# A change to a kernel

A Trainium2 kernel in raw Bass. Each change is traced through the code before it is run; then its result is given, and at the end why.

## The inputs

From the reference program:

~~~python
D_MODEL = 1024
BATCH = 1
SEQ = 512
DEPTH = 2
BRANCH_W = D_MODEL // 2
N_BRANCHES = 3
POOL_WINDOWS = (2, 4, 8, 16)
POOL_GROUPS = 4
POOL_GROUP_W = BRANCH_W // POOL_GROUPS
RET_HEADS = 4
RET_HEAD_DIM = BRANCH_W // RET_HEADS
RET_CHUNK = 128
ROPE_BASE = 10000.0
RWKV_HEAD_DIM = 64
RWKV_HEADS = BRANCH_W // RWKV_HEAD_DIM
RWKV_W_LORA = 64
RWKV_A_LORA = 64
RWKV_SHIFT_W = 3 * BRANCH_W + RWKV_W_LORA + RWKV_A_LORA
IN_SPLIT_SIZES = (BRANCH_W, BRANCH_W, BRANCH_W, BRANCH_W, BRANCH_W, BRANCH_W,
                  RWKV_SHIFT_W, BRANCH_W, N_BRANCHES * D_MODEL)
D_IN = sum(IN_SPLIT_SIZES)
NORM_EPS = 1e-6
RET_NORM_EPS = 1e-5
RWKV_NORM_EPS = 64e-5
D_MIX = D_MODEL
HEAD_DIM = 64
D_SC = D_MIX // 4
D_ATT = D_MIX // 2
D_CC = D_MIX // 4
N_Q_HEADS = D_ATT // HEAD_DIM
N_KV_HEADS = 2
GQA_GROUP = N_Q_HEADS // N_KV_HEADS
SC_WIDTH = 3
CC_WIDTH = 31
WINDOW = 128
BLOCK = 128
ROPE_THETA = 10000.0
D_FF = 2816
LN_EPS = 1e-5
ALPHA = (2.0 * DEPTH) ** 0.25
def setup_inputs(seed=0):
    out = dict(first_inputs(seed))
    for name, value in second_inputs(seed + 1).items():
        if name != "x":
            out[name + "_2"] = value
    return out
def setup_inputs(seed=0):
    import zlib
    import numpy as np
    out = dict(_drawn_inputs(seed))
    spreads = {}
    factors = {'b_ada': 4.332,
     'pool_scale': 3.501,
     'ret_norm_g': 6.714,
     'rwkv_w2': 7.247,
     'rwkv_a0': 7.234,
     'rwkv_k_k': 4.161,
     'rwkv_k_a': 4.036,
     'rwkv_ln_w': 6.194,
     'rwkv_ln_b': 40.415,
     'attn_sink_2': 8.0,
     'cc_conv_b_2': 8.0,
     'cc_ln_g_2': 8.0,
     'cc_ln_b_2': 8.0}
    for name, (base, spread) in spreads.items():
        noise = np.random.default_rng([zlib.crc32(name.encode()), seed]).standard_normal(out[name].shape)
        drawn = base * np.exp(spread * noise) if base else spread * noise
        out[name] = __import__('jax').numpy.asarray(drawn.astype(out[name].dtype))
    for name, factor in factors.items():
        out[name] = (out[name] * factor).astype(out[name].dtype)
    return out
~~~

## The kernel

This version passes the check below. Parts that the changes do not touch are left out, as marked.

~~~python
from contextlib import ExitStack
import itertools
import numpy as np
import concourse.bass as bass
from concourse import mybir
F32 = mybir.dt.float32
FR = mybir.dt.float32r
I32 = mybir.dt.int32
U32 = mybir.dt.uint32
ALU = mybir.AluOpType
ACT = mybir.ActivationFunctionType
AX = mybir.AxisListType
# ... lines 13 to 26 left out
        self.pieces = []
        self.at = {}
    def add(self, key, name, index, spans):
        self.at[key] = len(self.pieces)
        flat = [(name, index, s, n) for s, n in spans]
        col, room = [], 128
# ... lines 33 to 103 left out
    for n, (name, index, pieces) in enumerate(units):
# ... lines 105 to 111 left out
        at = 0
# ... lines 113 to 116 left out
def t_pieces(col, k0=0, nk=8, groups=1):
    return tuple((k0 + 128 * k, col + 128 * g, 128) for g in range(groups) for k in range(nk))
# ... lines 119 to 128 left out
        assert key not in self.new, key
# ... lines 130 to 141 left out
def mix(main, side, main_steps, side_steps):
    done = n = 0
    for _ in main:
        n += 1
        while done < side_steps and done * main_steps < n * side_steps:
            next(side, None)
            done += 1
    for _ in range(done, side_steps):
        next(side, None)
def drain(gen):
    for _ in gen:
        pass
# ... lines 154 to 162 left out
    for i, _ in enumerate(gen, 1):
# ... lines 164 to 166 left out
    for i, _ in enumerate(main, 1):
# ... lines 168 to 171 left out
class Kernel:
# ... lines 173 to 187 left out
    def alloc(self, ctx, name, width, dt=F32):
        room = -(-width // LINE) * LINE
        return ctx.enter_context(self.nc.sbuf_tensor(name, [128, room], dt))[:, 0:width]
    def col(self, key, j=0):
        c = self.colspec.at[key] + j
        return self.cols[:, c:c + 1]
    def bank(self, key):
        return self.banks[self.bank_of[key]]
# ... lines 196 to 203 left out
    def memory(self):
# ... lines 205 to 228 left out
        self.tmp = [a(f"tmp{i}", 512) for i in range(2)]
        self.banks = [ctx.enter_context(nc.psum_tensor(f"bank{i}", [128, 512], F32)) for i in range(8)]
# ... lines 231 to 237 left out
        self.em, self.st, self.hs = b("em", 64), b("st", 256), b("hs", 12)
        self.SP, self.YN = b("SP", 256), b("YN", 256)
        self.KH = b("KH", 2048)
# ... lines 241 to 247 left out
        self.oh, self.ol = b("oh", 2048, FR), b("ol", 2048, FR)
# ... lines 249 to 256 left out
        self.qr, self.kr, self.sw = b("qr", 512, c=cw), b("kr", 512, c=cw), b("sw", 512, c=cw)
# ... lines 258 to 261 left out
        self.sg2, self.ogs = b("sg2", 4096, c=cw), b("ogs", 2048, c=cw)
# ... lines 263 to 268 left out
        self.bc = d("bc", 2048)
# ... lines 270 to 296 left out
HALF = lambda x, j: x[:, j * 512:(j + 1) * 512]
# ... lines 298 to 302 left out
SIDE = (337, 321)
# ... lines 304 to 306 left out
class Lane:
# ... lines 308 to 315 left out
    def up(self, *keys):
        self.n += 1
        for key in keys:
            self.k.marks.put(key, self.name, self.n)
        return self.k.sem(self.name), 1
# ... lines 321 to 326 left out
    def wait_ge(self, *keys):
        if self.serial:
            self.reach(self.name, self.n)
        for key in keys:
            self.reach(*self.k.marks.of(key))
    def wait_raw(self, n):
        self.reach(f"raw{n % RAW}", 16 * (n // RAW + 1))
    def at(self, name):
        self.mark((name, self.name))
# ... lines 336 to 358 left out
        for _ in range(16):
# ... lines 360 to 370 left out
    def steps(self, n=8, mid=None):
        i = self.take()
        for s in range(n):
            if self.paced and s in self.at_steps and self.room():
                self.one()
            if s == n - 1:
                self.spend(i)
            yield
            if mid and s == n // 2 - 1:
                mid()
    def along(self, *ops):
        ops = itertools.chain(*ops)
        for _ in self.steps():
            next(ops, None)
            yield
        drain(ops)
    def now(self, n=8):
        drain(self.steps(n))
    def adas_of(self, l):
        return itertools.chain(self.columns_of(l + 1) if l + 1 < DEPTH else iter(()), self.ada(l, (4, 5)))
    def chunks(self, l):
        for c in range(4):
            for g in range(2):
                yield from self.chunk(l, c, g)
        yield
        yield
        self.tail(l, 3, 1)
        yield
        yield
        yield
        self.tail_end(l, 3, 1)
        yield
    def tail_end(self, l, c, g):
        pass
# ... lines 405 to 408 left out
        for _ in range(n):
# ... lines 410 to 412 left out
        for m, _ in enumerate(itertools.chain(self.conv_units(l), self.out_half(l)), 1):
# ... lines 414 to 419 left out
class TensorE(Lane):
# ... lines 421 to 430 left out
    def bank(self, rota, key):
        slot = rota.take()
        if slot in self.k.slots:
            self.wait_ge(("free", self.k.slots[slot]))
        self.k.slots[slot] = key
        self.k.bank_of[key] = slot
        return self.k.banks[slot]
# ... lines 438 to 447 left out
    def unit(self, name, index, pieces):
        wh, wl, i = self.coming(name, index, pieces)
        self.wait_ge(("hi", i), ("lo", i))
        return wh, wl, i
    def three(self, out, ah, al, bh, bl, first, last):
        e = self.e
        e.matmul(out, ah, bh, start=first, stop=False, skip_group_check=True)
        e.matmul(out, ah, bl, start=False, stop=False, skip_group_check=True)
        return e.matmul(out, al, bh, start=False, stop=last, skip_group_check=True)
    def turn(self, bank, ins, key):
        for j, x in enumerate(ins):
            t = self.e.transpose(bank[:, j * 128:(j + 1) * 128], x, self.k.ident[:, :])
        return t.then_inc(*self.up(key))
    def gemm(self, keys, name, index, col, xh, xl, ready, rota, nk=8, pieces=None):
        wh, wl, i = self.unit(name, index, pieces or t_pieces(col, 0, nk, len(keys)))
        for g, key in enumerate(keys):
            bank = self.bank(rota, key)
            for k in range(nk):
                c = slice((g * nk + k) * 128, (g * nk + k + 1) * 128)
                self.wait_ge(*ready(k))
                t = self.three(bank[:, :], wh[:, c], wl[:, c], HALF(xh, k), HALF(xl, k), k == 0, k == nk - 1)
                if k == nk - 1:
                    t.then_inc(*(self.up(key, ("used", i)) if g == len(keys) - 1 else self.up(key)))
                yield
    def halves(self, keys, name, index, pieces, st):
        k = self.k
        jobs = []
        for key, p in zip(keys, pieces):
            jobs.append((key,) + self.coming(name, index, p) + (self.bank(self.all4, key),))
        for hf in range(2):
            for n, (key, wh, wl, i, bank) in enumerate(jobs):
                self.wait_ge(("hi", i), ("lo", i), ("hh", st, 2 * hf + 1, 1), ("hl", st, 2 * hf + 1, 1))
                for d in range(8):
                    c, x = slice(128 * d, 128 * d + 128), slice(512 * d + 256 * hf, 512 * d + 256 * hf + 256)
                    t = self.three(bank[:, 256 * hf:256 * hf + 256], wh[:, c], wl[:, c], k.hh[:, x], k.hl[:, x], d == 0, d == 7)
                if hf:
                    t.then_inc(*self.up(key, ("used", i)))
                elif n == 2 or n == (1 if st[0] == "A" else 0):
                    self.to_hT_tile(st, 2 + n // 2)
    def tiles(self, keys, name, index, k0s, col, xh, xl, ready, rota, late):
        banks = [self.bank(rota, key) for key in keys]
        nk, held = 2 * len(k0s), []
        for ui, k0 in enumerate(k0s):
# ... lines 491 to 493 left out
            if ui == len(k0s) - 1:
                order = [(h, j, t) for t in range(4) for h in held for j in range(2)]
            else:
                order = [(h, j, t) for h in held for j in range(2) for t in range(4)]
# ... lines 498 to 511 left out
    def to_hT_tile(self, st, t, rota=None):
# ... lines 513 to 539 left out
        bank = self.bank(self.ps, ("xT", d))
# ... lines 541 to 556 left out
    def ada(self, l, blocks):
        k = self.k
        for q in blocks:
            bank = self.bank(self.adas, ("ad", l, q))
            for ui in range(4):
                wh, wl, i = self.unit("w_ada", (l,), n_pieces(256 * ui, 512 * q))
# ... lines 563 to 576 left out
    def rows(self, l):
        k = self.k
        for i in range(4):
            bank = self.bank(self.ps, ("row", l, i))
            self.wait_ge(("dg", l, i), ("ones",))
            self.e.matmul(bank[:, :], k.ones[:, :], k.tmp[i % 2][:, :], start=True, stop=True).then_inc(*self.up(("row", l, i)))
# ... lines 583 to 585 left out
    def layer_a(self, l, nxt):
        k = self.k
        st = ("A", l)
        wa = tuple(x for d in range(8) for x in ((128 * d, 3584, 64), (128 * d, 4672, 64)))
        keys = [("wa", l), ("wr", l, 0), ("pu", l, 0), ("pz", l, 0)]
        pieces = [wa, t_pieces(3072), t_pieces(0), t_pieces(512)]
        if l:
            self.halves(keys, "w_in", (l,), pieces, st)
        else:
            self.first(keys, "w_in", (l,), pieces)
        side = itertools.chain(self.pool(l), self.branch(l, 0, 1))
        mix(self.rwkv(l), whole(side), 37, 18)
# ... lines 598 to 608 stand in the diff
        self.w_out(l, nxt)
    def gate_unit(self, l, n, m):
        yield from self.proj(l, ("bg", l, n, m), 5248 + n * 1024 + m * 128, self.side3 if n else self.pool3)
# ... lines 612 to 626 left out
    def branch(self, l, n, gates):
        k = self.k
        oh, ol = ((k.oh, k.ol), (k.oh, k.ol), (k.oh, k.ol))[n]
        rota = (self.pool3, self.side3, self.all4)[n]
        for m2 in range(4):
            for m in (2 * m2, 2 * m2 + 1):
                if m >= gates:
                    yield from self.gate_unit(l, n, m)
            yield from self.gemm([("by", l, n, 2 * m2 + i) for i in range(2)], "w_branch", (l, n), 256 * m2, oh, ol,
                                 lambda d: (("oh", l, n, d), ("ol", l, n, d)), rota, nk=4)
# ... lines 637 to 645 stand in the diff
        for ui in range(4):
            wh, wl, i = self.unit("w_in", (l,), n_pieces(256 * ui, 2048))
            for j in range(2):
                d = 2 * ui + j
                for t in range(4):
                    x = slice(d * 512 + t * 128, d * 512 + (t + 1) * 128)
                    a = self.three(banks[t][:, :], k.hh[:, x], k.hl[:, x], HALF(wh, j), HALF(wl, j), d == 0, d == 7)
# ... lines 653 to 658 left out
    def retention(self, l):
        k = self.k
        for h in range(5):
            if h < 4:
                yield from self.proj(l, ("rqk", l, h, 0), 1024 + h * 128, self.side3)
            else:
                yield from self.gate_unit(l, 1, 0)
            if h:
                self.retain(l, h - 1)
            if h < 4:
                yield from self.proj(l, ("rqk", l, h, 1), 1536 + h * 128, self.side3)
            else:
                yield from self.gate_unit(l, 1, 1)
            if h:
                bank = self.bank(self.side3, ("rt", l, h - 1))
            for n, _ in enumerate(self.proj(l, ("rg", l, h), 2560 + h * 128, self.side3) if h < 4 else [0]):
                if h and n == 0:
                    self.wait_ge(("rn", l, h - 1))
                    self.turn(bank, [k.onat[:, i * 128:(i + 1) * 128] for i in range(4)], ("rt", l, h - 1))
                if h < 4:
                    yield
            if h < 4:
                for j in range(4):
                    bank = self.bank(self.side3, ("rs", l, h, j))
                    self.wait_ge(("rot", l, h, 0), ("rot", l, h, 1))
                    self.e.matmul(bank[:, 0:512 - 128 * j], k.kr[:, j * 128:(j + 1) * 128], k.qr[:, j * 128:512], start=True,
                                  stop=True).then_inc(*self.up(("rs", l, h, j)))
                    yield
            yield
        self.at(("rd", l))
    def retain(self, l, h):
        k = self.k
        bank = self.bank(self.side3, ("ro", l, h))
# ... lines 692 to 734 left out
        bank = self.bank(self.small3, key)
# ... lines 736 to 744 left out
    def chunk(self, l, c, g):
        k, e = self.k, self.e
        at, last = (l, c, g), (l, c - 1 + g, 1 - g)
        cs = slice(c * 128, (c + 1) * 128)
# ... lines 749 to 751 left out
        left = lambda KB, p, q: KB[q:q + 64, p * 512 + c * 128:p * 512 + (c + 1) * 128]
# ... lines 753 to 761 left out
        for lv, n in LEVELS:
# ... lines 763 to 786 left out
        bank = self.bank(self.ps, ("cW", at))
# ... lines 788 to 795 left out
        bank = self.bank(self.ps, ("cS", at))
# ... lines 797 to 808 left out
        bank = self.bank(self.ps, ("cY", at))
# ... lines 810 to 818 left out
    def grams(self, name, at, lhs, rhs, heads):
        banks = [self.bank(self.ps, (name, at, j)) for j in range(2)]
# ... lines 821 to 828 left out
        bank = self.bank(self.ps, ("cT", (l, c, g)))
# ... lines 830 to 841 left out
        st = (name, l)
# ... lines 843 to 863 left out
        st = ("mix", l)
# ... lines 865 to 880 left out
        for n, _ in enumerate(self.conv_pair(l, 0), 1):
# ... lines 882 to 897 left out
        side = self.beside(l)
# ... lines 899 to 905 left out
        keys = [("pj", st, 1, t) for t in range(4)]
        for n, _ in enumerate(self.tiles(keys, "w_out_2", (l,), OUT_ROWS, 512, k.xh8, k.xl8, lambda d: (), self.last4, 4)):
# ... lines 908 to 911 left out
        k, st = self.k, ("mix", l)
        self.mark(("hlast", ("ffn2", l)))
        units, banks = [], []
# ... lines 915 to 936 left out
        bank = self.bank(self.ps, ("qt", l, t))
# ... lines 938 to 941 left out
        bank = self.bank(self.ps, ("kt", l, a))
# ... lines 943 to 954 left out
        for _ in range(60):
            yield
        bank = self.bank(self.norm1, ("cm", l))
# ... lines 958 to 962 left out
        bank = self.bank(self.norm1, ("cv", l))
# ... lines 964 to 971 left out
        for n, at in enumerate(BLOCKS):
# ... lines 973 to 983 left out
        bank = self.bank(self.rows_rota, ("aot", l, nb))
# ... lines 985 to 999 left out
        at = (l, nb, kvh)
# ... lines 1001 to 1022 left out
class VectorE(Lane):
    at_steps = (2, 6)
    norm_steps = (54, 60, 63, 64, 66, 71)
    def tt(self, o, a, b, op):
        return self.e.tensor_tensor(o, a, b, op)
# ... lines 1028 to 1036 left out
    def lower(self, lo, x, hi, waits, key):
        self.wait_ge(*waits)
        self.tt(lo, x, hi.bitcast(F32), ALU.subtract).then_inc(*self.up(*key))
# ... lines 1040 to 1050 left out
        for _ in range(3):
# ... lines 1052 to 1151 left out
    def rows(self, l):
        k = self.k
        for i in range(4):
            c = 16 + 4 * i if i < 2 else 4 * i - 8
            self.wait_ge(("ident",), *([("row", l, i - 2)] if i > 1 else []))
            self.tt(V4(k.tmp[i % 2]), k.ident[:, :].unsqueeze(1).broadcast_to([128, 4, 128]),
                    k.mod[l][:, c:c + 4].unsqueeze(2).broadcast_to([128, 4, 128]), ALU.mult).then_inc(*self.up(("dg", l, i)))
            yield
    def modulate(self, st, t):
# ... lines 1161 to 1163 left out
        self.stt(xs, k.x_tile(t), k.stat[:, 4 + t:5 + t], k.KH[:, 0:1024], ALU.mult, ALU.mult).then_inc(*self.up())
        self.wait_ge(("rowc", st[1], 3))
        self.tt(xs, xs, k.KH[:, 1024:2048], ALU.add).then_inc(*self.up(("x", st, t)))
    def layer_a(self, l, nxt):
        k = self.k
        st = ("A", l)
        used = self.halves(st) if l else self.first()
        self.wait_ge(*([("xd", t) for t in range(4)] if l else []))
        self.e.memset(k.PP[:, 0:1], 0.0).then_inc(*self.up(("pp0", l)))
        self.give_back(used[:1])
        for i in used[1:]:
            self.spend(i)
        side = itertools.chain(self.pool(l), self.branch(l, 0, 1))
        mix(self.rwkv(l), whole(side), 37, 18)
# ... lines 1178 to 1193 stand in the diff
    def gate_unit(self, l, n, m):
        yield from self.steps()
    def pool(self, l):
# ... lines 1197 to 1199 left out
        for g in range(5):
            if g:
                yield from self.steps()
            if g:
                self.wait_ge(("pd", l, g - 1))
                self.stt(sg, k.bank(("pd", l, g - 1))[:, :], k.col(("pool_scale", l), g - 1), sg, ALU.mult, ALU.mult).then_inc(
# ... lines 1206 to 1228 left out
    def branch(self, l, n, gates):
        left = ()
        for m2 in range(4):
            for m in (2 * m2, 2 * m2 + 1):
                if m >= gates:
                    yield from self.along(left)
                    left = ()
            yield from self.steps()
            left = self.gated(l, n, m2)
            if n != 1:
                drain(left)
        drain(left)
        if n == 2:
            k = self.k
            self.lower(HALF(k.ml, 7), HALF(k.mrg, 7), HALF(k.mh, 7), [("mh", l, 7)], [("ml", l, 7)])
    def gated(self, l, n, m2):
        k = self.k
        for m in (2 * m2, 2 * m2 + 1):
            s = HALF(k.sg2, m) if n == 2 else k.tmp[m % 2][:, :]
            acc = HALF(k.mrg, m)
            y = ("by", l, n, m)
# ... lines 1250 to 1253 left out
            if n:
                self.wait_ge()
                self.tt(acc, acc, s, ALU.add).then_inc(*self.up(("bt", l, n, m)))
                yield
            if n == 2 and m:
                self.lower(HALF(k.ml, m - 1), HALF(k.mrg, m - 1), HALF(k.mh, m - 1), [("mh", l, m - 1)], [("ml", l, m - 1)])
# ... lines 1260 to 1276 stand in the diff
                     *([("rs", l, h - 1, 3)] if h else []))
        self.tt(dst, bank[:, :], k.cosr[:, :], ALU.mult).then_inc(*self.up())
        yield
        self.tt(sw[0:64, :], bank[64:128, :], k.sinr[64:128, :], ALU.mult).then_inc(*self.up())
        yield
        self.tt(sw[64:128, :], bank[0:64, :], k.sinr[0:64, :], ALU.mult).then_inc(*self.up(("free", key)))
        yield
        self.wait_ge()
        self.tt(dst, dst, sw, ALU.add).then_inc(*self.up(("rot", l, h, j)))
# ... lines 1286 to 1288 left out
        for _ in range(4):
# ... lines 1290 to 1300 left out
    def retention(self, l):
        k = self.k
        if l == 0:
            drain(self.spare)
            self.wait_ge(("sin", 1))
            self.ts(k.sinr[:, :], k.sinr[:, :], k.misc[:, 1:2], -1.0, ALU.mult, ALU.mult).then_inc(*self.up(("tab",)))
        for h in range(5):
# ... lines 1308 to 1314 stand in the diff
                drain(self.finish(l, 3))
            if h < 4:
                yield from self.along(self.finish_and_rope(l, h))
                self.wait_ge(("rgs", l, h))
                self.tt(k.sgr[:, :], k.bank(("rg", l, h))[:, :], k.sgr[:, :], ALU.mult).then_inc(
                    *self.up(("rgz", l, h), ("free", ("rg", l, h))))
                for j in range(4):
                    self.wait_ge(("rs", l, h, j), ("gmask",), *([("ro", l, h - 1)] if h else []))
                    self.tt(k.pt[:, TRI[j]:TRI[j] + 128], k.bank(("rs", l, h, j))[:, 0:128], k.gmask[:, 128:256],
                            ALU.mult).then_inc(*self.up(("rp", l, h, j), *([("free", ("rs", l, h, 3))] if j == 3 else [])))
                    yield
            yield
        self.at(("rd", l))
# ... lines 1328 to 1345 left out
    def spread(self, l, h):
        st, ob = self.k.stat, self.k.bank(("ro", l, h))
        for i in range(4):
            self.wait_ge(("ro", l, h))
            self.e.bn_stats(st[:, 16 + 6 * i:22 + 6 * i], ob[:, i * 128:(i + 1) * 128]).then_inc(*self.up())
        yield
        for i in range(4):
            self.wait_ge()
            self.e.bn_aggr(st[:, 2 * i:2 * i + 2], st[:, 16 + 6 * i:22 + 6 * i]).then_inc(
                *self.up(*([("rst", l, h)] if i == 3 else [])))
        yield
    def level(self, l, h):
        k = self.k
        st, ob = k.stat, k.bank(("ro", l, h))
        for i in range(4):
            self.wait_ge(("rr", l, h), *([("rt", l, h - 1)] if h else []))
            self.ts(k.onat[:, i * 128:(i + 1) * 128], ob[:, i * 128:(i + 1) * 128], st[:, 2 * i:2 * i + 1],
                    st[:, 8 + i:9 + i], ALU.subtract, ALU.mult).then_inc(
                *self.up(*([("rn", l, h), ("free", ("ro", l, h))] if i == 3 else [])))
            if i % 2:
                yield
# ... lines 1367 to 1370 left out
    def rwkv(self, l):
# ... lines 1372 to 1375 left out
        for p in range(4):
# ... lines 1377 to 1449 left out
            self.e.tensor_copy(k.bon[:, :].rearrange("p (c h) -> p c h", c=4)[:, :, 2 * p:2 * p + 2],
# ... lines 1451 to 1465 stand in the diff
        G4, U = k.G4, k.U
        over = lambda x, n: x.unsqueeze(1).broadcast_to([128, n, 128])
# ... lines 1468 to 1470 left out
        masks = k.gmask[:, :].unsqueeze(1).broadcast_to([128, 2, 256])
# ... lines 1472 to 1480 left out
        yield
# ... lines 1482 to 1491 stand in the diff
                    *self.up(("free", ("ck", at, j)), *([("cG", at)] if j else [])))
            yield
            nb = 64 // n
            wb = k.bank(("cw", at, lv))
            self.wait_ge(("cw", at, lv), ("lmask",))
            if n < 32:
                m = (k.lmask[:, lv * 64:(lv + 1) * 64].rearrange("p (b n) -> p b n", n=n)
                     .unsqueeze(1).broadcast_to([128, 4, nb, n]))
                e.copy_predicated(FOUR_PART(U, 1, n), m, TIGHT(wb, n)).then_inc(
                    *self.up(("cu", at, lv + 1), ("free", ("cw", at, lv))))
            else:
                for b in range(nb):
                    s = 2 * n * b
                    self.wait_ge()
# ... lines 1506 to 1522 stand in the diff
            sv = k.bank(("cK", at))[:, 0:128].rearrange("p (t v) -> p t v", t=2)
            self.wait_ge(("cK", at))
            if c:
                sq = k.X[:, 0:128].rearrange("p (t v) -> p t v", t=2)
                self.tt(st, st, bc(1), ALU.mult).then_inc(*self.up())
                self.wait_ge()
                self.tt(sq, sv, bc(2), ALU.mult).then_inc(*self.up(("free", ("cK", at))))
                self.wait_ge()
                self.tt(st, st, sq, ALU.add).then_inc(*self.up())
            else:
                self.tt(st, sv, bc(2), ALU.mult).then_inc(*self.up(("free", ("cK", at))))
# ... lines 1534 to 1558 left out
        key = ("cT", (l, c, g))
# ... lines 1560 to 1591 left out
        tm, key = k.tmp[t % 2][:, :], ("wo", l, half, t)
# ... lines 1593 to 1612 left out
    def halves(self, st):
        used = [self.take() for _ in range(4)]
# ... lines 1615 to 1621 left out
    def ffn(self, l, name, ln, nxt, eps):
        k = self.k
        st = (name, l)
        self.at(st)
        used = self.halves(st)
# ... lines 1627 to 1637 left out
    def project(self, n, st, nxt, s, ln, eps, held=()):
# ... lines 1639 to 1684 left out
    def mixer(self, l):
        st = ("mix", l)
        self.at(st)
        used = [self.take() for _ in range(4)]
# ... lines 1689 to 1701 left out
        used = [self.take() for _ in range(2)]
# ... lines 1703 to 1708 left out
        side = self.beside(l)
        for _ in range(6):
# ... lines 1711 to 1750 left out
        for n, _ in enumerate(self.steps(), 1):
# ... lines 1752 to 1756 left out
        for _ in range(16):
# ... lines 1758 to 1818 left out
        for at in BLOCKS:
# ... lines 1820 to 1831 left out
        key = ("aot", l, nb)
# ... lines 1833 to 1860 left out
        at = (l, nb, kvh)
# ... lines 1862 to 1871 left out
class ScalarE(Lane):
# ... lines 1873 to 1889 left out
        for _ in range(3):
# ... lines 1891 to 1916 left out
    def ada(self, l, blocks):
        k = self.k
        for q in blocks:
# ... lines 1920 to 1928 left out
            self.e.copy(HALF(k.gate, q - 4), k.bank(key)[:, :]).then_inc(*self.up(("gate", l, q - 4), ("free", key)))
            yield
    def rows(self, l):
        k = self.k
        for i in range(4):
            key = ("row", l, i)
            self.wait_ge(key, *([("ol", l - 1, 2, 3)] if l else []))
            self.e.copy(HALF(k.KH, i), k.bank(key)[:, :]).then_inc(*self.up(("rowc", l, i), ("free", key)))
            yield
    def layer_a(self, l, nxt):
        k = self.k
        st = ("A", l)
        used = self.halves(st) if l else self.first()
        self.give_back(used[:1])
        for i in used[1:]:
            self.spend(i)
        self.wait_ge(("x", st, 3), *([("xd", t) for t in range(4)] if l else []))
        side = itertools.chain(self.pool(l), self.branch(l, 0, 1))
        mix(self.rwkv(l), whole(side), 37, 18)
# ... lines 1948 to 1961 stand in the diff
    def gate_unit(self, l, n, m):
        k = self.k
        yield from self.steps()
        key = ("bg", l, n, m)
        if n == 2:
            self.wait_ge(key, *ALL(("rd", l)))
            o = HALF(k.sg2, m)
        else:
            self.wait_ge(key, *([("bt", l, n, m - 2)] if m > 1 else [("bt", l, 0, m + 6)] if n else [("xo", l - 1, 1, 3)] if l else []))
            o = k.tmp[m % 2][:, :]
        self.act(o, k.bank(key)[:, :], ACT.Sigmoid).then_inc(*self.up(("bs", l, n, m), ("free", key)))
    def pool(self, l):
        k = self.k
        u, sg = k.pt1[:, 1024:1536], k.pt1[:, 1536:2048]
        for g in range(5):
# ... lines 1977 to 1980 left out
            if g:
                self.wait_ge(("pm", l, g - 1), ("hT", ("A", l), 3, 1) if l else ("xT", 7))
                self.e.copy(HALF(k.oh, g - 1), sg).then_inc(*self.up(("oh", l, 0, g - 1)))
# ... lines 1984 to 1986 left out
            self.e.copy(u, k.bank(("pu", l, g))[:, :]).then_inc(*self.up(("puc", l, g), ("free", ("pu", l, g))))
            if g:
                yield from self.steps()
            self.wait_ge(("pz", l, g), *([("ol", l, 0, g - 1)] if g else []))
            self.act(sg, k.bank(("pz", l, g))[:, :], ACT.Sigmoid).then_inc(*self.up(("pzs", l, g)))
    def branch(self, l, n, gates):
        k = self.k
        for m2 in range(4):
            for m in (2 * m2, 2 * m2 + 1):
                if m >= gates:
                    yield from self.gate_unit(l, n, m)
            yield from self.steps()
            if n == 2:
                for m in (2 * m2, 2 * m2 + 1):
                    self.wait_ge(("bt", l, 2, m), ("cY", (l, 3, 1)))
                    self.e.copy(HALF(k.mh, m), HALF(k.mrg, m)).then_inc(*self.up(("mh", l, m)))
# ... lines 2003 to 2015 stand in the diff
        for _ in range(4):
            yield from self.steps()
    def retention(self, l):
        k = self.k
        for h in range(5):
            yield from self.steps() if h < 4 else self.gate_unit(l, 1, 0)
            yield from self.steps() if h < 4 else self.gate_unit(l, 1, 1)
            if h < 4:
                yield from self.along(self.out_head(l, h - 1) if h else ())
                key = ("rg", l, h)
                self.wait_ge(key, *ALL(("ch", l)), *([("ol", l, 1, h - 1)] if h else []))
                self.act(k.sgr[:, :], k.bank(key)[:, :], ACT.Sigmoid).then_inc(*self.up(("rgs", l, h)))
                for j in range(4):
                    if j < 3:
                        key = ("rs", l, h, j)
                        n = 512 - 128 * j
                        self.wait_ge(key, ("rp", l, h, j))
                        self.e.copy(k.pt[:, TRI[j] + 128:TRI[j] + n], k.bank(key)[:, 128:n]).then_inc(
                            *self.up(("rpc", l, h, j), ("free", key)))
                    else:
                        self.mark(("rpc", l, h, j))
                    yield
            else:
                drain(self.out_head(l, 3))
            yield
        self.at(("rd", l))
    def out_head(self, l, h):
        k = self.k
        for _ in range(4):
# ... lines 2045 to 2051 left out
    def rwkv(self, l):
# ... lines 2053 to 2059 left out
        for p in range(4):
# ... lines 2061 to 2100 left out
            self.e.copy(vn, k.bank(key)[:, :].rearrange("p (c n) -> p c n", c=4)).then_inc(*self.up(("wvn", l, p), ("free", key)))
            self.wait_ge(("wbc", l, p))
    def sines(self, l):
        k = self.k
# ... lines 2105 to 2115 stand in the diff
        X, Y = k.X, k.Y
        before = [("cY", last), ("cvar", last)] if c or g else ALL(("ch", l))
        yield
        for name, o in (("BN", k.BN), ("KN", k.KN)):
            key = ("cn", name, at)
            self.wait_ge(key, *before)
            self.e.copy(o[:, :], k.bank(key)[:, 0:256]).then_inc(*self.up(("cnn", name, at), ("free", key)))
        yield
        for lv, n in LEVELS:
            key = ("ct", at, lv)
            self.wait_ge(key, *before)
            self.e.copy(TIGHT(X, n), FOUR_PART(k.bank(key), 0, n)).then_inc(*self.up(("cx", at, lv), ("free", key)))
# ... lines 2128 to 2130 left out
            self.e.copy(FOUR_PART(Y, 0, n), TIGHT(k.bank(key), n)).then_inc(*self.up(("cyy", at, lv), ("free", key)))
# ... lines 2132 to 2135 left out
        key = ("cW", at)
# ... lines 2137 to 2139 left out
        key = ("cS", at)
# ... lines 2141 to 2146 left out
        key = ("cT", (l, c, g))
# ... lines 2148 to 2176 left out
    def halves(self, st):
        used = [self.take() for _ in range(4)]
# ... lines 2179 to 2185 left out
    def ffn(self, l, name, nxt):
        k = self.k
        st = (name, l)
        self.at(st)
        used = self.halves(st)
# ... lines 2191 to 2203 left out
    def project(self, n, st, nxt, held=()):
# ... lines 2205 to 2220 left out
    def mixer(self, l):
        st = ("mix", l)
        self.at(st)
        used = [self.take() for _ in range(4)]
# ... lines 2225 to 2235 left out
        for n, _ in enumerate(self.conv_pair(l, 0), 1):
# ... lines 2237 to 2239 left out
        used = [self.take() for _ in range(2)]
# ... lines 2241 to 2247 left out
        side = self.beside(l)
# ... lines 2249 to 2259 left out
        key = ("qt", l, t)
# ... lines 2261 to 2264 left out
        key = ("kt", l, a)
# ... lines 2266 to 2269 left out
        key = ("kv", l, a)
# ... lines 2271 to 2275 left out
        key = ("cgt", l, j)
# ... lines 2277 to 2284 left out
        for _ in range(16):
# ... lines 2286 to 2301 left out
        for _ in range(60):
# ... lines 2303 to 2318 left out
        for at in BLOCKS:
# ... lines 2320 to 2333 left out
        key = ("aot", l, nb)
# ... lines 2335 to 2339 left out
        at = (l, nb, kvh)
# ... lines 2341 to 2351 left out
        at = (l, nb, kvh)
# ... lines 2353 to 2366 left out
class Pool(Lane):
# ... lines 2368 to 2373 left out
    def steps(self, n=8, mid=None):
        for s in range(n):
            yield
            if mid and s == n // 2 - 1:
                mid()
# ... lines 2379 to 2398 left out
    def layer_a(self, l, nxt):
        k, A = self.k, self.k.A
        if l:
            self.wait_ge(("bt", l - 1, 2, 7), ("oy", l - 1, 3))
# ... lines 2403 to 2416 left out
        if l:
            self.load(k.cosr[:, :], A["rot"][0], ("rot", l, 0))
# ... lines 2419 to 2426 stand in the diff
        self.wait_ge(*ALL(("out", l)))
        src = A["x"][0] if l == 0 else A["xd"]
        for t in range(4):
# ... lines 2430 to 2436 left out
    def ada(self, l, blocks):
        k = self.k
        for q in blocks:
            if q > 3:
                self.wait_ge(*([("adT", l, 4)] if q == 5 else [("xo", l - 1, 1, 3)] if l else [("tr", max(n for n in range(len(k.kinds)) if not k.kinds[n]))]))
                c = 2048 + 512 * (q - 4)
                self.load(k.gate[2:3, 512:1024], k.A["b_ada"][l:l + 1, c:c + 512], ("gateb", l, q))
            for _ in range(6):
                yield
    def last_gates(self, l, ms):
# ... lines 2447 to 2454 stand in the diff
        k, st = self.k, self.k.stat
        for h in range(5):
            yield from self.steps(8)
            if h == l == 0:
                self.wait_ge(("sin", 0), ("tab",))
                self.load(k.A["rot"][0], k.cosr[:, :], ("rotd", 0))
                self.load(k.A["rot"][1], k.sinr[:, :], ("rotd", 1))
            if h:
                v = st[:, 0:8].rearrange("p (i two) -> p i two", two=2)[:, :, 1]
                self.wait_ge(("rst", l, h - 1), ("gam",))
                self.e.tensor_tensor(st[:, 8:12], v, self.k.gam[:, 12 + 4 * h:16 + 4 * h], ALU.add).then_inc(*self.up())
                self.wait_ge()
                self.e.tensor_tensor(st[:, 8:12], st[:, 8:12], self.k.mhalf[:, 0:4], ALU.pow).then_inc(*self.up(("rr", l, h - 1)))
            yield from self.steps(8)
            if h < 4:
                yield from self.steps(12)
            yield
        self.wait_ge(("rotd", 0), ("rotd", 1))
        self.at(("rd", l))
# ... lines 2474 to 2496 left out
        st = ("mix", l)
# ... lines 2498 to 2503 left out
        for x, at, n in ((k.ccp, 0, 15), (k.ccp, 527, 32), (k.ccp, 1071, 17), (k.scp, 0, 1), (k.scp, 513, 32), (k.scp, 1057, 31)):
# ... lines 2505 to 2519 left out
        at, m = (1 + 2 * d, 2) if k.plan is not None else (0, 1)
# ... lines 2521 to 2579 left out
    for j, col in enumerate(spec.pieces):
        at = 0
        for name, index, s, n in col:
# ... lines 2583 to 2602 left out
~~~

## The check

Each version is built for the chip and then run in the instruction-level simulator with its race detector on. The run must end, and the outputs must be finite and agree with the reference within bounds. A version can fail by a data race, a semaphore race, a deadlock, NaN or inf, wrong values, a read of memory that it has not written, or a refusal by the build. The simulator fills memory that was never written with NaN and refuses most reads of bytes that still belong to an earlier tile.

## Change 1, to the kernel above

~~~diff
--- before.py
+++ after.py
@@ -598,11 +598,11 @@
         drain(side)
         self.at(("ch", l))
         side = itertools.chain(self.retained(l), weave(itertools.chain(
-            self.retention(l), self.last_gates(l, range(7)), self.branch(l, 1, 2), self.out_gates(l), self.last_gates(l, (7,))),
-            self.adas_of(l), 8))
+            self.retention(l), self.last_gates(l, range(7)), self.branch(l, 1, 2)), self.adas_of(l), 8))
         mix(self.chunks(l), side, 190, SIDE[l])
         drain(side)
         self.at(("out", l))
+        drain(self.out_part(l))
         self.mark(("hlast", nxt))
         drain(weave(self.branch(l, 2, 8), self.rows(l + 1) if l + 1 < DEPTH else iter(()), 8))
         self.at(("wo", l))
@@ -637,9 +637,10 @@
     def last_gates(self, l, ms):
         for m in ms:
             yield from self.gate_unit(l, 2, m)
-    def out_gates(self, l):
+    def out_part(self, l):
         for p in range(4):
             yield from self.proj(l, ("og", l, p), 4736 + p * 128, self.side3)
+        yield from self.gate_unit(l, 2, 7)
     def retained(self, l):
         k = self.k
         banks = [self.bank(self.all4, ("rv", l, t)) for t in range(4)]
@@ -1178,16 +1179,15 @@
         drain(side)
         self.at(("ch", l))
         side = itertools.chain(self.retained(l), weave(itertools.chain(
-            self.retention(l), self.last_gates(l, range(7)), self.branch(l, 1, 2), self.out_gates(l), self.last_gates(l, (7,))),
-            self.adas_of(l), 8))
+            self.retention(l), self.last_gates(l, range(7)), self.branch(l, 1, 2)), self.adas_of(l), 8))
         self.paced = True
         mix(self.chunks(l), side, 190, SIDE[l])
         drain(side)
+        self.at(("out", l))
+        drain(self.out_part(l))
         self.paced = False
-        self.at(("out", l))
         if l + 1 < DEPTH:
             self.mod_columns(l + 1)
-        self.rwkv_out(l)
         drain(weave(self.branch(l, 2, 8), self.rows(l + 1) if l + 1 < DEPTH else iter(()), 8))
         self.at(("wo", l))
         self.w_out(l, nxt)
@@ -1260,17 +1260,25 @@
     def last_gates(self, l, ms):
         for m in ms:
             yield from self.steps()
-    def out_gates(self, l):
-        k = self.k
+    def out_part(self, l):
         for p in range(4):
-            yield from self.steps()
-            key = ("og", l, p)
-            self.wait_ge(("ogs", l, p))
-            self.tt(HALF(k.ogs, p), HALF(k.ogs, p), k.bank(key)[:, :], ALU.mult).then_inc(*self.up(("ogz", l, p), ("free", key)))
+            yield from self.along(self.out_pair(l, p - 1) if p else ())
+        yield from self.along(self.out_pair(l, 3))
+    def out_pair(self, l, p):
+        k = self.k
+        y, z, key = HALF(k.KH, p), HALF(k.ogs, p), ("og", l, p)
+        self.wait_ge(("ogs", l, p))
+        self.tt(z, z, k.bank(key)[:, :], ALU.mult).then_inc(*self.up(("free", key)))
+        yield
+        self.wait_ge(("cyo", (l, 3, p // 2)))
+        self.tt(y, y, z, ALU.mult).then_inc(*self.up(("oy", l, p)))
+        for _ in range(4):
+            yield
+        self.lower(HALF(k.ol, p), y, HALF(k.oh, p), [("oh", l, 2, p)], [("ol", l, 2, p)])
     def rope(self, l, h, j):
         k = self.k
         dst = (k.qr, k.kr)[j][:, :]
-        sw = k.sw[:, :]
+        sw = k.tmp[j][:, :]
         key = ("rqk", l, h, j)
         bank = k.bank(key)
         self.wait_ge(key, *((("rot", l, 0), ("rot", l, 1)) if l else (("sin", 0),)), *ALL(("ch", l)),
@@ -1308,7 +1316,7 @@
             yield from self.along(self.vs if h == 0 else ())
             q = self.rope(l, h, 0) if h < 4 else ()
             if h:
-                yield from self.along(self.spread(l, h - 1), q, self.level(l, h - 1))
+                yield from self.along(self.spread(l, h - 1), itertools.islice(q, 1), self.level(l, h - 1), q)
             else:
                 yield from self.along(q)
             if h == 4:
@@ -1451,15 +1459,6 @@
                                k.bank(("wb", l, p))[:, 0:8].rearrange("p (c h) -> p c h", c=4)).then_inc(
                 *self.up(("wbc", l, p), ("free", ("wb", l, p))))
             self.wait_ge(("wvn", l, p))
-    def rwkv_out(self, l):
-        k = self.k
-        for p in range(4):
-            y = HALF(k.KH, p)
-            self.wait_ge(("cyo", (l, 3, p // 2)), ("ogz", l, p))
-            self.tt(y, y, HALF(k.ogs, p), ALU.mult).then_inc(*self.up(("oy", l, p)))
-            if p:
-                self.lower(HALF(k.ol, p - 1), HALF(k.KH, p - 1), HALF(k.oh, p - 1), [("oh", l, 2, p - 1)], [("ol", l, 2, p - 1)])
-        self.lower(HALF(k.ol, 3), HALF(k.KH, 3), HALF(k.oh, 3), [("oh", l, 2, 3)], [("ol", l, 2, 3)])
     def chunk(self, l, c, g):
         k, e = self.k, self.e
         at, last = (l, c, g), (l, c - 1 + g, 1 - g)
@@ -1482,10 +1481,21 @@
         yield
         if c or g:
             self.tail(*last)
+        em = k.em[:, 32 * g:32 * g + 32].rearrange("p (t j c) -> p t j c", t=2, j=4)
+        bc = lambda j: em[:, :, j, c].unsqueeze(2).broadcast_to([128, 2, 64])
+        st = k.st[:, g * 128:(g + 1) * 128].rearrange("p (t v) -> p t v", t=2)
+        spt = k.SP[:, :].rearrange("p (t j v) -> p t j v", t=2, j=2)
+        if c == g == 0:
+            self.wait_ge()
+            e.memset(k.SP[:, :], 0.0).then_inc(*self.up())
         for lv, n in LEVELS:
             yield
             if lv == 1 and (c or g):
                 self.tail_end(*last)
+            for j in range(2) if lv == 3 and c else ():
+                q = slice(64 * j, 64 * j + 64)
+                self.wait_ge()
+                self.tt(spt[q, :, j, :], st[q, :, :], bc(0)[q, :, :], ALU.mult).then_inc(*self.up(*([("cs", at)] if j else [])))
             for j in range(2) if lv == 2 else ():
                 self.wait_ge(("ck", at, j))
                 self.tt(four(j, 256), pair("ck", j), masks, ALU.mult).then_inc(
@@ -1506,17 +1516,6 @@
                     e.tensor_copy(V4(U)[s:s + n, :, s + n:s + 2 * n], TIGHT(wb, n)[s:s + n, :, b, :]).then_inc(
                         *self.up(*([("cu", at, lv + 1), ("free", ("cw", at, lv))] if b == nb - 1 else [])))
             yield
-        em = k.em[:, 32 * g:32 * g + 32].rearrange("p (t j c) -> p t j c", t=2, j=4)
-        bc = lambda j: em[:, :, j, c].unsqueeze(2).broadcast_to([128, 2, 64])
-        st = k.st[:, g * 128:(g + 1) * 128].rearrange("p (t v) -> p t v", t=2)
-        spt = k.SP[:, :].rearrange("p (t j v) -> p t j v", t=2, j=2)
-        if c == g == 0:
-            self.wait_ge()
-            e.memset(k.SP[:, :], 0.0).then_inc(*self.up())
-        for j in range(2) if c else ():
-            q = slice(64 * j, 64 * j + 64)
-            self.wait_ge()
-            self.tt(spt[q, :, j, :], st[q, :, :], bc(0)[q, :, :], ALU.mult).then_inc(*self.up(*([("cs", at)] if j else [])))
         yield
         yield
         if c < 3:
@@ -1948,14 +1947,13 @@
         drain(side)
         self.at(("ch", l))
         side = itertools.chain(self.retained(l), weave(itertools.chain(
-            self.retention(l), self.last_gates(l, range(7)), self.branch(l, 1, 2), self.out_gates(l), self.last_gates(l, (7,))),
-            self.adas_of(l), 8))
+            self.retention(l), self.last_gates(l, range(7)), self.branch(l, 1, 2)), self.adas_of(l), 8))
         self.paced = True
         mix(self.chunks(l), side, 190, SIDE[l])
         drain(side)
+        self.at(("out", l))
+        drain(self.out_part(l))
         self.paced = False
-        self.at(("out", l))
-        self.rwkv_out(l)
         drain(weave(self.branch(l, 2, 8), self.rows(l + 1) if l + 1 < DEPTH else iter(()), 8))
         self.at(("wo", l))
         self.w_out(l, nxt)
@@ -2003,13 +2001,20 @@
     def last_gates(self, l, ms):
         for m in ms:
             yield from self.gate_unit(l, 2, m)
-    def out_gates(self, l):
+    def out_part(self, l):
         k = self.k
         for p in range(4):
-            yield from self.steps()
+            yield from self.along(self.out_pair(l, p - 1) if p else ())
             key = ("og", l, p)
             self.wait_ge(key, *ALL(("rd", l)))
             self.act(HALF(k.ogs, p), k.bank(key)[:, :], ACT.Sigmoid).then_inc(*self.up(("ogs", l, p)))
+        yield from self.along(self.out_pair(l, 3))
+        yield from self.last_gates(l, (7,))
+    def out_pair(self, l, p):
+        for _ in range(3):
+            yield
+        self.wait_ge(("oy", l, p), ("by", l, 1, 7))
+        self.e.copy(HALF(self.k.oh, p), HALF(self.k.KH, p)).then_inc(*self.up(("oh", l, 2, p)))
     def retained(self, l):
         if l == 0:
             self.sines(l)
@@ -2105,11 +2110,6 @@
         for i, x in enumerate((k.cosr[:, :], k.sinr[:, :])):
             self.wait_ge(("ang", i))
             self.act(x, x, ACT.Sin).then_inc(*self.up(("sin", i)))
-    def rwkv_out(self, l):
-        k = self.k
-        for p in range(4):
-            self.wait_ge(("oy", l, p), ("by", l, 1, 7))
-            self.e.copy(HALF(k.oh, p), HALF(k.KH, p)).then_inc(*self.up(("oh", l, 2, p)))
     def chunk(self, l, c, g):
         k = self.k
         at, last = (l, c, g), (l, c - 1 + g, 1 - g)
@@ -2419,8 +2419,7 @@
             self.load(k.sinr[:, :], A["rot"][1], ("rot", l, 1))
         self.e.memset(k.Y[:, :], 0.0).then_inc(*self.up(("cz", l)))
         side = itertools.chain(self.retained(l), weave(itertools.chain(
-            self.retention(l), self.last_gates(l, range(7)), self.branch(l, 1, 2), self.out_gates(l), self.last_gates(l, (7,))),
-            self.adas_of(l), 8))
+            self.retention(l), self.last_gates(l, range(7)), self.branch(l, 1, 2)), self.adas_of(l), 8))
         mix(self.chunks(l), side, 190, SIDE[l])
         drain(side)
         self.at(("out", l))
@@ -2447,8 +2446,6 @@
         yield from self.steps(8 * len(ms))
     def branch(self, l, n, gates):
         yield from self.steps(32 + 8 * (8 - gates))
-    def out_gates(self, l):
-        yield from self.steps(32)
     def retained(self, l):
         yield from self.steps(32)
     def retention(self, l):
~~~

### Trace

**Step 1. The hunks, in order.**
- TensorE `layer_a`: `out_gates` and gate 7 leave the woven side. `drain(self.out_part(l))` follows `at(("out", l))` and precedes the `hlast` mark.
- TensorE `out_part`: four `("og", l, p)` projections in `side3`, then `gate_unit(l, 2, 7)`.
- VectorE `layer_a`: the same move; `rwkv_out` goes and `paced` stays on longer.
- VectorE `out_part`/`out_pair`: `ogs`, `KH`, `oh`, `ol`, banks `og`, keys `oy`, `ol`; `ogz` disappears.
- `rope`: scratch is `tmp[j]` instead of `sw`.
- VectorE `retention`: the rope is cut by `islice(q, 1)` around `level`.
- VectorE `chunk`: the `SP` clear moves before the levels, the `SP` products to `lv == 3`.
- ScalarE `layer_a`, `out_part`, `out_pair`: same move, copies `KH` to `oh`, then `last_gates(l, (7,))`.
- Pool: loses `out_gates`.

**Step 2. Does `tmp[j]` collide with gate scratch?**
Gates of branches 0 and 1 write `k.tmp[m % 2]` on ScalarE. Branch 0 lies before `("ch", l)`, and `rope` waits on `*ALL(("ch", l))`. At h = 4 ScalarE writes tmp[0] after `("bg", l, 1, 0)`. TensorE issues that projection after the h = 3 score matmuls, behind `self.wait_ge(("rot", l, h, 0), ("rot", l, h, 1))`. Matmuls start and complete in program order (the Trainium skill, TensorE page), so the `bg` mark implies both adds have read their scratch. From head to head, `("rs", l, h - 1, 3)` closes the reuse for j = 0 and j = 1 alike. The operands stay fp32 SBUF with the same partition ranges.

**Step 3. The split rope.**
For h = 1: `spread` yields twice, `islice(q, 1)` passes the `dst` product, `level` yields twice, and `q` resumes with both scratch halves and the add. `islice` consumes exactly one item. For h = 4, `q` is an empty tuple and both uses yield nothing. `level` waits for `rr`, which Pool makes from `rst`, issued by `spread` just before; it also waits for `rt` of head h − 2, a turn already issued. No wait goes round in a circle here.

**Step 4. The moved `SP` writes.**
Chunk (1, 1) at `lv == 3` overwrites `SP` while chunk (1, 0) may have read it. By then VectorE has passed `("cw", at, lv)` of an earlier level; that chain goes through ScalarE's copy into `X`, which waits on `before = [("cY", last), ("cvar", last)]`. The old readers are therefore finished. `st` for (1, 0) was updated within chunk (0, 0), earlier on the same engine, and a bare `self.wait_ge()` stands before each product. `em`, `bc`, `st`, `spt` are defined before use and not rebound in the printed loop lines. The clear at c = g = 0 now precedes the first `cw` wait; any overlay of `SP` is in omitted lines. Does the final level rely on `cs` coming late? For c = 0 there is no `cs` at all, so the `U` dependency cannot rest on it.

**Step 5. Data of `out_part`.**
VectorE waits `("ogs", l, p)`, multiplies the bank into `ogs` and frees it. It then waits `("cyo", (l, 3, p // 2))`, whose tail was issued in `chunks`, and marks `oy`. ScalarE's `out_pair` waits `oy` and `("by", l, 1, 7)`, then marks `oh`, and `lower` waits `oh`. The order p = 0, 1, 2, 3 agrees in both lanes. `ogz` was read only by the removed `rwkv_out`. `rows` still waits `("ol", l - 1, 2, 3)` before overwriting `KH`. The `hlast` mark now follows the last projections reading `hh` and `hl`. Pool's x load after `out` was already concurrent with `KH`, `ogs`, `oh` and `ol`.

**Step 6. Does each lane count the same weight units?**
`steps` begins `i = self.take()` and ends with `self.spend(i)`; `along` runs one `steps()`. Each TensorE projection or gemm calls `coming` once, and the lanes number units by `take`, as `used = [self.take() for _ in range(4)]` against the four jobs of `halves` shows.

TensorE `out_part`: og0, og1, og2, og3, bg7, so 5 units.
VectorE: p = 0, 1, 2, 3 give four `along` calls, then `along(self.out_pair(l, 3))`, so 5 takes.
ScalarE: four `along` calls, then `yield from self.along(self.out_pair(l, 3))` is the fifth, and `yield from self.last_gates(l, (7,))` enters `gate_unit`, whose own `yield from self.steps()` is a sixth.

The old code had 4 `steps` plus one gate, 5 in both lanes. Pool's `steps` has no `take`, so it gives no compensation.

**Step 7. Is the sixth take made up later?**
ScalarE `branch(l, 2, 8)` makes one `steps()` per m2, four takes, equal to TensorE's four gemms. `halves` and `mixer` take fixed numbers. Nothing gives the extra one back, so ScalarE runs one unit ahead after layer 0 and two ahead after layer 1.

**Step 8. What the offset does.**
Call bg7 unit u. ScalarE's fifth step takes u, its sixth takes u + 1, the first `w_branch` gemm of branch 2, and spends it before `self.act(...)` of bg7. The body of `spend` is left out. TensorE's `("used", i)` mark is what frees a weight slot, so a refill emitted on the strength of unit u + 1 waits for that gemm. The gemm takes banks from `all4`, whose `bank` waits on `("free", ...)` of the earlier holder. Where that holder is bg7's bank, and if its release sits on ScalarE behind the refill, that is a circle. The rota contents are left out, so this particular meeting is not certain.

The shift persists: in the next layers ScalarE steps ask for unit i + 1's use before evacuating unit i's bank, and TensorE may need that bank. At the end of the program the lane asks for units beyond the last, for which TensorE never makes a `used` mark. If a refill waits for such a mark, that is either a wait nothing can meet or a missing key at build.

**Step 9. Forecast.**
Rope scratch, split, `SP` and `out_part` data are ordered by the printed waits. The ScalarE lane's extra unit is certain on every schedule. Its expected effect is lanes waiting on each other; a builder exception over a missing unit comes second, and a harmless surplus remains possible because `take` and `spend` are not printed. The forecast is a deadlock.

Verdict before the run: it deadlocks (chance of passing: 14 in 100).

### Result

The version deadlocked.

~~~text
DeadlockException: Deadlock detected!
simulate(): machine quiescent with 45 timeline(s) still parked — deadlock:
  core 0 I-18392: parked on SemWait { wait: SyncWait { sync_type: semaphore, id: 177, ant_name: Some("pool"), wait_mode: sem_ge_imm, wait_value: Some(41), wait_reg: None }, receive_overhead_ns: 7 }
  core 0 I-24590: parked on SemWait { wait: SyncWait { sync_type: semaphore, id: 176, ant_name: Some("pe"), wait_mode: sem_ge_imm, wait_value: Some(409), wait_reg: None }, receive_overhead_ns: 8 }
  core 0 I-28031: parked on SemWait { wait: SyncWait { sync_type: semaphore, id: 100, ant_name: Some("act"), wait_mode: sem_ge_imm, wait_value: Some(398), wait_reg: None }, receive_overhead_ns: 35 }
  core 0 I-28677: parked on SemWait { wait: SyncWait { sync_type: semaphore, id: 100, ant_name: Some("act"), wait_mode: sem_ge_imm, wait_value: Some(397), wait_reg: None }, receive_overhead_ns: 0 }
  core 0 I-3530: parked on SemWait { wait: SyncWait { sync_type: semaphore, id: 101, ant_name: Some("dve"), wait_mode: sem_ge_imm, wait_value: Some(702), wait_reg: None }, receive_overhead_ns: 29 }
[cut]
~~~

## Trying a fix

Steps 6 and 8 found this. The message fits ScalarE's refill waiting for `pe` 409, likely a `used` mark. Gate 7 and `out_pair(l, 3)` must share one unit.

~~~diff
--- before.py
+++ after.py
@@ -2009,6 +2009,9 @@
             self.wait_ge(key, *ALL(("rd", l)))
             self.act(HALF(k.ogs, p), k.bank(key)[:, :], ACT.Sigmoid).then_inc(*self.up(("ogs", l, p)))
-        yield from self.along(self.out_pair(l, 3))
-        yield from self.last_gates(l, (7,))
+        pair = self.out_pair(l, 3)
+        for _ in self.last_gates(l, (7,)):
+            next(pair, None)
+            yield
+        drain(pair)
     def out_pair(self, l, p):
         for _ in range(3):
~~~

ScalarE now takes five units in `out_part`, as TensorE and VectorE do. The last copy into `oh` still falls at the fourth step, and the sigmoid of gate 7 follows gate 7's own unit, so its bank is released without the next gemm. Left-out code may still hide a race on `tmp` during the woven ada work, or on `SP` through its earlier clear. The deadlock itself should be gone. Chance of passing: 77 in 100.

The patched version passed the check.

The pass confirms that ScalarE's extra take caused the deadlock, and that the moved `SP` writes and the `tmp[j]` scratch hid no second fault that this check finds. The patch cures the fault, was not run on a chip, and gives up no part of the change, since the last copy into `oh` still runs beside a unit. Which waits formed the circle stays open, because `spend` and the rotas are left out.

## Why change 1 failed

The rule is one take in VectorE and in ScalarE for each weight unit that TensorE gets from `coming`. It comes from the code: `steps` begins with `self.take()`, and both `along` and `gate_unit` run it. Before the change, four `steps` and one gate matched TensorE's five units in each of the two lanes.

A chip would hang too: the Trainium skill's page on debugging hangs lists unsatisfiable semaphore waits as a cause.

The trace in hindsight. Step 6 decided it, and its count holds. The result settles the doubt left in steps 8 and 9: the surplus is neither harmless nor refused at build, and ends in a deadlock while simulating. Steps 7 and 8 rested on the unprinted `take` and `spend`, and the bank circle through `all4` is not confirmed. Step 4 left any overlay of `SP` open; the patched version keeps the early clear and passed, so the check finds no fault there.

To carry over. When work moves between parallel lanes that count shared units by position, recount the takes of each lane against the units TensorE issues, including a take hidden in a helper such as `gate_unit`.
